# A change to a kernel

A Trainium2 kernel in raw Bass. Each change is traced through the code before it is run; then its result is given, and at the end why.

## The inputs

From the reference program:

~~~python
D_MODEL = 1024
BATCH = 1
SEQ = 512
DEPTH = 1
N_MIXERS = 4
MIX_WIDTH = 256
HEAD_DIM = 64
N_HEADS = 4
NORM_EPS = 1e-6
NEG_INF = -1e30
GDN_CONV = 4
GDN_CHUNK = 64
SG_CHUNK = 128
SG_GROUPS = 4
SG_GROUP_DIM = MIX_WIDTH // SG_GROUPS
RWKV_DECAY_RANK = 64
RWKV_A_RANK = 64
RWKV_GN_EPS = 64e-5
RW_WIDTH = 3 * MIX_WIDTH + RWKV_DECAY_RANK + RWKV_A_RANK
NSA_KV_DIM = HEAD_DIM
NSA_CMP_LEN = 32
NSA_CMP_STRIDE = 16
NSA_CMP_RATIO = NSA_CMP_LEN // NSA_CMP_STRIDE
NSA_CMP_HIDDEN = 64
NSA_SEL_BLOCK = 64
NSA_N_SEL = 8
NSA_FORCE_BONUS = 1e4
NSA_WINDOW = 256
NSA_Q_BLOCK = 128
NSA_SEL_Q_BLOCK = 64
IN_SPLITS = (
    3 * MIX_WIDTH,
    N_HEADS,
    N_HEADS,
    MIX_WIDTH,
    MIX_WIDTH,
    MIX_WIDTH,
    MIX_WIDTH,
    RW_WIDTH,
    MIX_WIDTH,
    MIX_WIDTH,
    6 * NSA_KV_DIM,
    3 * N_HEADS,
    MIX_WIDTH,
    N_MIXERS * D_MODEL,
)
IN_OFFSETS = tuple(sum(IN_SPLITS[: i + 1]) for i in range(len(IN_SPLITS) - 1))
D_IN = sum(IN_SPLITS)
DEPTH_2 = 2
def setup_inputs(seed=0):
    out = dict(first_inputs(seed))
    for name, value in second_inputs(seed + 1).items():
        if name != "x":
            out[name + "_2"] = value
    return out
def setup_inputs(seed=0):
    import zlib
    import numpy as np
    out = dict(_drawn_inputs(seed))
    spreads = {}
    factors = {'sg_ln_gain': 4.47,
     'sg_ln_bias': 8.0,
     'sg_b_s': 3.12,
     'rw_w_up': 5.35,
     'rw_a0': 5.534,
     'rw_k_k': 4.156,
     'rw_k_a': 4.079,
     'rw_gn_bias': 8.0,
     'nsa_cmp_pos': 6.628,
     'norm_mix_g_2': 8.0,
     'norm_mlp_g_2': 2.785,
     'qk_gain_a_2': 8.0,
     'lambda_a_2': 6.512,
     'subln_g_a_2': 8.0,
     'qk_gain_b_2': 8.0,
     'gate_bias_2': 8.0}
    for name, (base, spread) in spreads.items():
        noise = np.random.default_rng([zlib.crc32(name.encode()), seed]).standard_normal(out[name].shape)
        drawn = base * np.exp(spread * noise) if base else spread * noise
        out[name] = jnp.asarray(drawn.astype(out[name].dtype))
    for name, factor in factors.items():
        out[name] = (out[name] * factor).astype(out[name].dtype)
    return out
~~~

## The kernel

This version passes the check below. Parts that the changes do not touch are left out, as marked.

~~~python
import itertools
import math
import numpy as np
import concourse.bass as bass
import concourse.mybir as mybir
from concourse.alu_op_type import AluOpType as ALU
ACT = mybir.ActivationFunctionType
F32 = mybir.dt.float32
F32R = mybir.dt.float32r
I32 = mybir.dt.int32
AX_X = mybir.AxisListType.X
P = 128
T = 512
D = 1024
NT = T // P
ND = D // P
H = 4
E = 64
MIX = 256
EPS = 1e-6
# ... lines 21 to 27 left out
ROOTS_AT = ND * T + NT * 8 + 2 * NT * MIX + 6 * (T + 3) + 7 * (T + 1)
MASKS = 9 * P + 64
KINDS = ("gdn", "rwkv")
LN_AND_EXP = "natural_log_exp_and_others"
class Signal:
# ... lines 33 to 37 left out
    def one(self):
        self.count += 1
        return self.sem, 1
    def dma(self):
        self.count += 16
        return self.sem, 16
    def at(self, k):
        assert k > 0
        return self.sem, self.base + k
    def order_of(self, names):
        self.names = {n: j + 1 for j, n in enumerate(names)}
        assert len(self.names) == len(names)
    def step(self, name):
        assert self.names[name] == self.count - self.base + 1, (name, self.count - self.base)
        return self.one()
    def after(self, name):
        return self.sem, self.base + self.names[name]
    def all_of_stage(self, k):
        return self.sem, self.base + k
# ... lines 57 to 63 left out
def weight_plan(a):
    plan = []
    w = a["w_in"][0]
    for name, ranges in P1_CHUNKS.items():
        width, parts = p1_width(name), []
# ... lines 69 to 105 left out
class Weights:
    def __init__(self, nc, arrays):
        at = (nc.sbuf_base + 31) // 32 * 32
        self.ring = nc.alloc_sbuf_tensor("weight_ring", [P, RING, SLOT], F32)
# ... lines 110 to 118 left out
        def width(key):
# ... lines 120 to 124 left out
        self.before = [max([j for j in range(m) if self.hi_slot[j] == self.hi_slot[m]], default=None)
                       for m in range(len(self.in_parts))]
# ... lines 127 to 130 left out
        for n, (_, parts) in enumerate(self.plan):
            count[n % RING] += 16 * len(parts)
            self.need.append(count[n % RING])
    def take(self, pe, key, width):
        n = self.number[key]
        pe.wait_ge(self.landed[n % RING].sem, self.need[n])
        s = self.ring[:, n % RING, :]
        return s[:, 0:SLOT // width * width].rearrange("p (k c) -> p k c", c=width)
    def piece(self, q):
        m, j = q // PIECES_OF_CHUNK, q % PIECES_OF_CHUNK
        n, width = self.in_parts[m], self.widths[m]
        view = lambda s: s[:, 0:ND * width].rearrange("p (k c) -> p k c", c=width)
        rows = slice(j * ND // PIECES_OF_CHUNK, (j + 1) * ND // PIECES_OF_CHUNK)
        return n, m, [view(s)[:, rows, :] for s in (self.ring[:, n % RING, :], self.hi[self.hi_slot[m]][:],
                                                    self.lo[:, n % RING, :])]
    def split_hi(self, act):
        n, m, (w, hi, _) = self.piece(self.next_hi)
        if self.next_hi % PIECES_OF_CHUNK == 0:
            act.wait_ge(self.landed[n % RING].sem, self.need[n])
            if self.before[m] is not None:
                signal, value = self.released[self.in_parts[self.before[m]]]
                act.wait_ge(signal.sem, value)
        act.activation(hi, w, ACT.Copy).then_inc(self.hi_done, 1)
        self.next_hi += 1
    def split_lo(self, eng):
        n, m, (w, hi, lo) = self.piece(self.next_lo)
        eng.wait_ge(self.hi_done, self.next_lo + 1)
        eng.tensor_tensor(lo, w, hi.bitcast(F32), ALU.subtract).then_inc(self.lo_done, 1)
        self.next_lo += 1
# ... lines 160 to 164 left out
    def parts(self, key):
        n = self.number[key]
        m = self.in_parts.index(n)
        width = self.widths[m]
        view = lambda s: s[:, 0:ND * width].rearrange("p (k c) -> p k c", c=width)
        return view(self.hi[self.hi_slot[m]][:]), view(self.lo[:, n % RING, :])
    def wait_parts(self, pe, key, k):
        m = self.in_parts.index(self.number[key])
        if k % (ND // PIECES_OF_CHUNK) == 0:
            pe.wait_ge(self.lo_done, PIECES_OF_CHUNK * m + k * PIECES_OF_CHUNK // ND + 1)
    def release(self, signal):
        self.released.append((signal, signal.count))
    def feed(self, sp):
        limit = len(self.plan) if self.limit is None else self.limit
        while self.loaded < min(limit, len(self.released) + RING):
# ... lines 180 to 185 left out
            for view, offset, *among in self.plan[n][1]:
# ... lines 187 to 192 left out
                sp.dma_start(dst, view).then_inc(*self.landed[n % RING].dma())
            self.loaded += 1
PIECES_OF_CHUNK = 4
# ... lines 196 to 199 left out
PAR = {}
# ... lines 201 to 217 left out
class Squares:
    def __init__(self, kernel, gain=None):
        self.kernel, self.gain = kernel, gain
        place = lambda j, n: kernel.arena[:, SPLIT_AT - j * T:SPLIT_AT - (j - n) * T].rearrange("p (n t) -> p n t", t=T)
        self.rows = [place(4, 2)] + ([place(6, 2)] if gain else [])
        self.totals = [place(1, 1)[:, 0, :]] + ([place(2, 1)[:, 0, :]] if gain else [])
    def square(self, act, k, src):
        signals = self.kernel
        if k >= 2:
            act.wait_ge(*signals.squares_added.at(max(1, k - 2)))
        if self.gain:
            act.activation(self.rows[1][:, k % 2, :], src, ACT.Square, scale=self.gain(k)).then_inc(*signals.act_order.one())
        act.activation(self.rows[0][:, k % 2, :], src, ACT.Square).then_inc(*signals.row_squared.one())
    def add(self, dve, k):
        signals = self.kernel
        dve.wait_ge(*signals.row_squared.at(k + 1))
        if k >= 2:
            dve.wait_ge(*signals.squares_added.at(k - 1))
        for j in reversed(range(len(self.rows))):
            total = self.totals[j]
            ins = dve.tensor_tensor(total, self.rows[j][:, 0, :] if k == 1 else total, self.rows[j][:, k % 2, :], ALU.add)
            if j:
                ins.then_inc(*signals.dve_order.one())
        ins.then_inc(*signals.squares_added.one())
class Normalisation:
    def __init__(self, kernel, gain, shift, rs, dst, squares=None, first_mean=None):
# ... lines 244 to 250 stand in the diff
            ins = pe.matmul(k.bank[6 + j], k.ones[:], self.squares.totals[j], start=True, stop=True)
        ins.then_inc(*k.squares_summed.one())
    def mean(self, dve):
        k = self.kernel
        dve.wait_ge(*k.squares_summed.at(1))
        if self.first_mean is None:
            ins = dve.tensor_scalar(self.rs, k.bank[6], 1.0 / D, EPS, ALU.mult, ALU.add)
        else:
            dve.tensor_scalar(self.first_mean, k.bank[6], 1.0 / D, EPS, ALU.mult, ALU.add).then_inc(*k.mean_first.one())
            dve.wait_ge(*k.mean_first.at(1))
            ins = dve.scalar_tensor_tensor(self.rs, self.first_mean, EPS * D, k.bank[7], ALU.mult, ALU.add)
        ins.then_inc(*k.mean_done.one())
    def root(self, act):
        k = self.kernel
        act.wait_ge(*k.mean_done.at(1))
        act.activation(self.rs, self.rs, ACT.Ln, scale=1.0 if self.first_mean is None else 1.0 / D)\
           .then_inc(*k.log_done.one())
        act.wait_ge(*k.log_done.at(1))
        act.activation(self.rs, self.rs, ACT.Exp, scale=-0.5).then_inc(*k.root_done.one())
    def first_root(self, act):
        k, mean = self.kernel, self.first_mean
        act.activation(mean, mean, ACT.Ln).then_inc(*k.log_done.one())
# ... lines 273 to 279 stand in the diff
    def vector(self, dve):
        for k in range(ND):
            self.vector_row(dve, k)
    def vector_and_second(self, dve, second, behind=None):
        for k in range(ND + 2):
            if k < ND:
                self.vector_row(dve, k)
            if k >= 2:
                second(k - 2)
            if behind is not None:
                behind(k)
# ... lines 291 to 307 left out
class Modulation:
# ... lines 309 to 318 left out
        self.hi, self.ones = rounded[:, 1024:1536], rounded[:, 1536:1536 + P]
# ... lines 320 to 334 left out
    def load(self, eng):
        k, q = self.kernel, self.loads
        c, half = q // 2, q % 2
        if q >= 2:
            eng.wait_ge(*k.ada_used.at(q - 1))
        eng.dma_start(self.w[:, half], columns(self.source, 512 * c, 512, 4 * half, 4)).then_inc(*k.ada_landed[half].dma())
        self.loads += 1
# ... lines 342 to 359 left out
    def scalar(self, act, n):
        k = self.kernel
        if n == 0:
            act.activation(self.ones, k.ones[:], ACT.Copy).then_inc(*k.mod_ones.one())
# ... lines 364 to 391 left out
        for _ in range(self.steps(n)):
# ... lines 393 to 415 left out
        for j, (at, name) in enumerate(((8, "norm_mix_g_2"), (32, "norm_mlp_g_2"))):
# ... lines 417 to 420 left out
    def __init__(self, kernel, squares, by_class=False):
        self.kernel, self.squares = kernel, squares
# ... lines 423 to 436 left out
class Turns:
# ... lines 438 to 447 left out
    def load(self, eng):
# ... lines 449 to 474 left out
        seq = kernel.order(dve, kernel.dve_order)
# ... lines 476 to 521 left out
class Reach:
# ... lines 523 to 529 left out
    def take(self):
        kernel = self.kernel
        self.lam, self.lsum = kernel.take(2, 2, 2, E), kernel.take(4)
        self.place, self.above = kernel.take(1), kernel.take(3)
    def load(self, eng):
        kernel = self.kernel
        a, landed = kernel.a, kernel.params_landed
        for l in range(2):
            eng.dma_start(kernel.subln[:, l, :], a["subln_g_a_2"][l:l + 1].broadcast_to([P, P])).then_inc(*landed.dma())
            eng.dma_start(self.lam[:, l], a["lambda_a_2"][l:l + 1].rearrange("l a e -> l (a e)")
                          .broadcast_to([P, 4 * E])).then_inc(*landed.dma())
    def scalar(self, act):
        kernel = self.kernel
        act.wait_ge(*kernel.lam_summed.at(1))
        act.activation(self.lsum, self.lsum, ACT.Exp).then_inc(*kernel.lam_done.one())
# ... lines 545 to 553 left out
    def vector(self, dve):
        kernel = self.kernel
        LAM = [0.8 - 0.6 * math.exp(-0.3 * l) for l in range(2)]
        seq = kernel.order(dve, kernel.dve_order)
# ... lines 558 to 576 left out
        dve.wait_ge(*kernel.params_landed.all_of_stage(16 * 4))
# ... lines 578 to 602 left out
    def first_result(self, dve, k):
        kernel = self.kernel
        x, gain = kernel.xT[:, k, :], kernel.par[:, PAR["final_gain"] + k:PAR["final_gain"] + k + 1]
        dve.scalar_tensor_tensor(x, x, gain, kernel.first_roots, ALU.mult, ALU.mult).then_inc(*kernel.dve_order.one())
class Kernel:
    def __init__(self, nc, arrays, out):
        self.nc, self.a, self.out = nc, arrays, out
        Signal.everyone = []
        self.w = Weights(nc, arrays)
        self.banks = nc.alloc_psum_tensor("bank", [P, 8, 512], F32)
        self.bank = [self.banks[:, b, :] for b in range(8)]
        sb = self.sb
        self.xT = sb("xT", [P, ND, T])
        h_at = (nc.sbuf_base + 31) // 32 * 32
        self.hT = sb("hT", [P, ND, T])
        self.ident = sb("ident", [P, P])
        self.ones = sb("ones", [P, P])
        self.par = sb("par", [P, PAR_N])
        at = (nc.sbuf_base + 31) // 32 * 32
        self.arena = sb("arena", [P, ARENA])
# ... lines 623 to 629 left out
                        for j, p in enumerate(("hi", "lo"))]
        self.w.hi = [part(f"chunk_hi_{j}", [SLOT], at + 4 * (CHUNKS_AT + (1 - j) * SLOT)) for j in range(2)]
        self.first_hi = part("first_h_hi", [ND, T], at)
        self.w.hi += [part(f"first_chunk_hi_{j}", [SLOT], at + 4 * (ARENA - (2 - j) * SLOT)) for j in range(2)]
# ... lines 634 to 639 stand in the diff
        self.act_order = Signal(nc, "act_order")
        self.dve_order = Signal(nc, "dve_order")
        self.pool_order = Signal(nc, "pool_order")
        self.act_ready = Signal(nc, "act_ready")
        self.dve_ready = Signal(nc, "dve_ready")
# ... lines 645 to 651 left out
        self.row_squared, self.squares_added = Signal(nc, "row_squared"), Signal(nc, "squares_added")
# ... lines 653 to 678 left out
    def take(self, *dims):
        n = math.prod(dims)
        v = self.arena[:, self.top:self.top + n]
        self.top += n
        assert self.top <= ARENA, (self.top, ARENA)
        if len(dims) == 1:
            return v
        names = "abcd"[:len(dims)]
        return v.rearrange(f"p ({' '.join(names)}) -> p {' '.join(names)}",
                           **{names[j]: dims[j] for j in range(1, len(dims))})
    def end_stage(self, name):
        for s in Signal.everyone:
            s.base = s.count
        if name == STOP:
            with self.nc.Block() as block:
                @block.sync
                def _(sp):
                    for s in self.w.landed:
                        sp.wait_ge(*s.all())
            raise Stop
    def order(self, eng, signal):
        def seq(ins):
            ins.then_inc(*signal.one())
            eng.wait_ge(*signal.all())
        return seq
    def load(self):
        nc, a = self.nc, self.a
# ... lines 706 to 711 stand in the diff
                seq = self.order(pool, self.pool_order)
                pool.memset(self.ones[:], 1.0).then_inc(*self.pool_order.one())
                seq(pool.memset(self.ident[:], 0.0))
                pool.affine_select(out=self.ident[:], in_=self.ident[:], compare_op=ALU.not_equal, fill=1.0,
                                   base=0, pattern=[[-1, P]], channel_multiplier=1).then_inc(*self.pool_ready.one())
# ... lines 717 to 724 stand in the diff
                    ins.then_inc(*self.mm_done.one())
                pe.wait_ge(*self.params_landed.all_of_stage(16 * len(PAR_ROWS)))
                pe.wait_ge(*self.evac_dve.at(1))
                n = PAR_SPLIT
                pe.transpose(self.bank[0][:, 0:n], rows[0:n, 0, :], self.ident[0:n, 0:n])
                m = PAR_N - PAR_SPLIT
                pe.transpose(self.bank[0][:, n:n + m], rows[0:m, 1, :],
                             self.ident[0:m, 0:m]).then_inc(*self.mm_done.one())
            @block.vector
            def _(dve):
# ... lines 735 to 740 stand in the diff
            def _(act):
                for name, n in PAR_ROWS:
                    c0 = PAR[name]
                    half, r = (0, c0) if c0 < PAR_SPLIT else (1, c0 - PAR_SPLIT)
                    v = a[name]
                    while len(v.shape) > 1:
# ... lines 747 to 804 stand in the diff
        self.after_ys = self.top
        self.ab = self.take(NT, 8)
        self.z_gdn = self.take(NT, MIX)
# ... lines 808 to 810 left out
        assert self.top == ROOTS_AT
# ... lines 812 to 821 left out
        mean, rstd = self.take(NT, H), self.take(NT, H)
        assert self.top <= ARENA - 2 * SLOT
        self.top = after_inputs
# ... lines 825 to 850 left out
        square = acc.rearrange("p a t -> p (a t)").rearrange("p (i c) -> p i c", i=NT)
        layer_dve, layer_act = self.att.mixed, self.att.copied
        layer_dve.order_of(["mean0", "mean", "centred", "sq", "var0", "var", "normed0", "normed1", "normed", "tables"])
        layer_act.order_of(["tanh", "root"])
        qkvT, rwT = self.qkvT, self.rwT
        convolved, shifted = {6 + c: c for c in range(6)}, {12 + c: c for c in range(7)}
        self.mixed_dve.order_of([("conv", c) for c in range(6)] + [("shift", c) for c in range(7)])
        self.mixed_act.order_of([("silu", c) for c in range(6)])
        NB = 8
        h, h_first, h_split, norm = (self.first_hi, self.split_h[1]), self.shifted, self.pool_ready, self.norm
# ... lines 861 to 873 left out
        by_act = list(itertools.accumulate(kind == "tokens" for _, kind, *_ in tiles))
        last = [t + 1 == len(tiles) or tiles[t + 1][0] != tiles[t][0] for t in range(len(tiles))]
        place = [sum(x[0] == tile[0] for x in tiles[:t]) for t, tile in enumerate(tiles)]
# ... lines 877 to 882 stand in the diff
                    if t >= NB:
                        if by_dve[t - NB]:
                            pe.wait_ge(*self.evac_dve.at(by_dve[t - NB]))
# ... lines 886 to 899 left out
                                                stop=k == ND - 1 and b_ == 1)
                    ins.then_inc(*self.mm_done.one())
                    if last[t]:
# ... lines 903 to 909 stand in the diff
                        self.w.split_hi(act)
                    if t - 2 in convolved:
                        c = convolved[t - 2]
# ... lines 913 to 915 left out
                    if (name, i) == ("zz", 1):
                        act.wait_ge(*self.mixed_dve.after(("shift", 6)))
                        act.activation(rwT[0:E, 6, 1:], rwT[0:E, 6, 1:], ACT.Tanh).then_inc(*layer_act.step("tanh"))
                        act.activation(self.cond, self.par[:, PAR["c_2"]:PAR["c_2"] + ND], ACT.Silu)\
                           .then_inc(*self.act_order.one())
                    if (name, i, kind) == ("ab", 1, "tokens"):
                        act.preload_act_table_set(LN_AND_EXP)
                        act.wait_ge(*layer_dve.after("var"))
                        act.activation(rstd, rstd, ACT.Ln).then_inc(*self.act_order.one())
                        act.wait_ge(*self.act_order.all())
                        act.activation(rstd, rstd, ACT.Exp, scale=-0.5).then_inc(*layer_act.step("root"))
                    if kind == "features":
                        continue
                    act.wait_ge(*self.mm_done.at(t + 1))
                    if name in ("ab", "keys"):
                        act.wait_ge(*self.evac_dve.at(by_dve[t]))
# ... lines 932 to 934 left out
                    elif name == "zz":
                        act.activation(self.sg[:, i, 512:], out[:, 0:MIX], ACT.Silu).then_inc(*self.act_order.one())
# ... lines 937 to 942 left out
                for t, (name, kind, i, lo, n) in enumerate(tiles):
                    if name == "keys" and kind == "tokens":
                        act.activation(self.ns[:, i, TM_NG:TM_NG + 12], self.bank[t % NB][:, E:E + 12], ACT.Sigmoid)\
                           .then_inc(*self.act_order.one())
            @block.vector
            def _(dve):
# ... lines 949 to 955 stand in the diff
                    dve.wait_ge(*self.evac_dve.at(c + 1))
                    if c >= 2:
                        dve.wait_ge(*self.mixed_act.after(("silu", c - 2)))
# ... lines 959 to 966 left out
                def shift(c):
                    dve.wait_ge(*self.pool_order.at(2))
                    dve.wait_ge(*self.evac_dve.at(8 + c + 1))
# ... lines 970 to 978 left out
                def normalise():
# ... lines 980 to 996 left out
                    dve.wait_ge(*layer_act.after("root"))
# ... lines 998 to 1017 left out
                for t, (name, kind, i, lo, n) in enumerate(tiles):
# ... lines 1019 to 1027 left out
                    if kind == "features":
                        dve.wait_ge(*self.mm_done.at(t + 1))
                        dve.tensor_copy(features[name][i], out[:]).then_inc(*self.evac_dve.one())
                    elif name == "ab":
                        dve.wait_ge(*self.mm_done.at(t + 1))
                        dve.tensor_copy(self.ab[:, i, :], out[:, 0:8]).then_inc(*self.dve_order.one())
                        dve.tensor_copy(self.ns[:, i, TM_VS:TM_VS + E], out[:, 8 + MIX:n]).then_inc(*self.evac_dve.one())
                    elif name == "keys":
                        dve.wait_ge(*self.mm_done.at(t + 1))
                        dve.tensor_copy(self.ns[:, i, TM_VW:TM_VW + E], out[:, 0:E]).then_inc(*self.evac_dve.one())
            @block.gpsimd
            def _(pool):
# ... lines 1040 to 1043 left out
                pool.wait_ge(*self.mm_done.at(28))
# ... lines 1045 to 1088 left out
    def attention(self, name, units, groups, parts=1, beside=None):
        nc = self.nc
        keep = self.top
# ... lines 1092 to 1111 left out
        with nc.Block() as block:
            @block.tensor
            def _(pe):
# ... lines 1115 to 1153 left out
                def sums(n, u):
# ... lines 1155 to 1228 left out
            def _(sp):
                self.w.feed(sp)
        self.top = keep
        self.end_stage(name)
    def preparations(self):
# ... lines 1234 to 1241 left out
        at = ARENA - MASKS
# ... lines 1243 to 1257 left out
        keep = self.top
# ... lines 1259 to 1279 left out
        with nc.Block() as block:
# ... lines 1281 to 1299 left out
            def _(pool):
                pool.wait_ge(*self.sg_landed.all())
                pool.affine_select(out=w_rows, in_=w_rows, compare_op=ALU.is_ge, fill=0.0, base=0,
                                   pattern=[[0, H], [-1, P]], channel_multiplier=1)\
                    .then_inc(*pool_done.step("w_rows"))
# ... lines 1305 to 1341 left out
            def _(dve):
# ... lines 1343 to 1379 left out
                for g in range(H):
                    dve.wait_ge(*mm.after(f"mixed{g // 2}"))
                    cols = slice(g * E, (g + 1) * E)
# ... lines 1383 to 1397 left out
        self.top = keep
        self.end_stage("preparations")
    def sparse_attention(self):
# ... lines 1401 to 1406 left out
        for i in range(NT):
            qs = [self.nsa_qT[half(h % 2), h // 2, i * P:(i + 1) * P] for h in range(H)]
            kinds = [(0, 0, None), (1, 0, TM_VS), (2, max(0, i - 2), TM_VW)]
            for kind, b0, vcol in kinds:
                g = len(groups)
                part_of[g] = q
                for h in range(H):
# ... lines 1414 to 1422 left out
                    units.append(dict(parts=[part], values=values, group=g,
                                      cols=(h * E, h * E + values[0].shape[-1])))
# ... lines 1425 to 1428 left out
                def take_out(dve, seq, bank, i=i, kind=kind, g=g):
                    q0 = part_of[g]
                    y = self.y_nsa[:, i, :].rearrange("p (h e) -> p h e", h=H)
                    sums = bank[:, 0:MIX].rearrange("p (h e) -> p h e", h=H)
# ... lines 1433 to 1448 left out
        self.top = self.after_mixer_inputs
    def masks(self, pool):
        CH = 64
        seq = self.order(pool, self.pool_order)
# ... lines 1453 to 1481 left out
    def operands(self):
# ... lines 1483 to 1486 left out
        hT = self.hT[:, :, :].rearrange("p k t -> p (k t)")
# ... lines 1488 to 1490 left out
        sq = ring[:, 2 * D:4 * D]
# ... lines 1492 to 1504 left out
        tm.update(B=kk, A=A, R=ec, K=en)
# ... lines 1506 to 1511 left out
        gc, ssk, mean = (self.take(NT * H) for _ in range(3))
# ... lines 1513 to 1534 left out
        with nc.Block() as block:
            @block.tensor
            def _(pe):
# ... lines 1538 to 1543 left out
                def sums(mask, b0):
                    for j in range(2):
                        ins = pe.matmul(self.bank[b0 + j].rearrange("p (i c) -> p i c", i=2), mask,
                                        self.wa[:, 2 * j:2 * j + 2, 0:MIX], start=True, stop=True)
                    return ins
# ... lines 1549 to 1726 left out
                did(dve.tensor_reduce(mean, per_head(b), AX_X, ALU.add), "mean")
# ... lines 1728 to 1743 left out
            def _(sp):
                self.w.feed(sp)
        self.end_stage("operands")
    def inverse(self, kind, buffers, bank0):
# ... lines 1748 to 1757 left out
        bank = [self.bank[bank0 + j] for j in range(2)]
        both = self.banks[:, bank0:bank0 + 2, :]
# ... lines 1760 to 1768 left out
        order = [(s, c) for s in range(H) for c in range(2)]
# ... lines 1770 to 1829 left out
        def scalar(act, i):
# ... lines 1831 to 1846 left out
            for c in range(2):
                ins = act.activation(U[i % 2][rows(c), :], bank[c][rows(c), 0:H * CH], ACT.Copy,
                                     scale=1.0 if gdn else -1.0)
# ... lines 1850 to 1853 left out
        def vector(dve, i):
# ... lines 1855 to 1861 left out
            if gdn:
                D = halves(ins_["D"][:, i, :])
# ... lines 1864 to 1905 left out
    def scan(self, kind, buffers, bank0):
# ... lines 1907 to 1912 left out
        S, Sd, Un, y, square = (buffers[n] for n in ("S", "Sd", "Un", "y", "square"))
        post, mean = buffers["post"], buffers["mean"]
# ... lines 1915 to 2050 left out
    def recurrences(self):
# ... lines 2052 to 2054 left out
        for n, kind in enumerate(KINDS):
# ... lines 2056 to 2061 left out
            buffers.update(S=[state[:, 0:P], state[:, P:]], Sd=more[:, 0:P], post=more[:, P:P + H],
                           mean=more[:, P + H:P + 2 * H])
# ... lines 2064 to 2073 left out
            def _(pe):
                side_by_side(0, pe)
            @block.scalar
            def _(act):
                act.preload_act_table_set(LN_AND_EXP)
                side_by_side(1, act)
            @block.vector
            def _(dve):
                side_by_side(2, dve)
            @block.sync
            def _(sp):
                self.w.feed(sp)
        self.top = self.after_mixer_inputs
        self.end_stage("rwkv")
    def split_products(self, name, tiles, inputs, norm=None, guest=None, tail=None, beside=None):
# ... lines 2089 to 2092 left out
        pieces = []
# ... lines 2094 to 2124 left out
        with nc.Block() as block:
            @block.scalar
            def _(act):
# ... lines 2128 to 2132 left out
                for n in range(len(pieces) + PIECES + (tail is not None)):
                    if guest:
                        guest.scalar(act, n)
                    if n < len(pieces):
# ... lines 2137 to 2141 left out
                        for j, (src, hi, _) in enumerate(splits(n)):
                            if norm is not None and t == 0 and j:
                                act.wait_ge(*norm.ready(k0 + j - 1))
# ... lines 2145 to 2206 left out
            def _(sp):
                if beside is not None:
                    beside.load(sp)
                self.w.feed(sp)
# ... lines 2211 to 2213 left out
    def gated_sum(self, name, mixT, plan, inputs, norm=None, guest=None):
# ... lines 2215 to 2227 left out
                def add(e, seq, ps, c=c, j=j, buf=buf):
                    if j == 0:
                        return e.tensor_tensor(mixT[:, c, :], ps, gates[:, buf, :], ALU.mult)
                    seq(e.tensor_tensor(self.scratch[:], ps, gates[:, buf, :], ALU.mult))
                    return e.tensor_tensor(mixT[:, c, :], mixT[:, c, :], self.scratch[:], ALU.add)
# ... lines 2233 to 2235 left out
        self.split_products(name, tiles, inputs, norm, guest)
        self.top -= 2 * T
    def merge(self):
# ... lines 2239 to 2249 left out
            return branches
        inputs = {0: self.by_k(self.hT, self.split_h)}
        for i in range(4):
# ... lines 2253 to 2258 stand in the diff
        self.top = 0
        turns = Turns(self)
        assert self.top <= self.after_ys
        self.top = before
        col = lambda k: self.par[:, PAR["final_gain"] + k:PAR["final_gain"] + k + 1]
        tail = RowTail(self, Squares(self, col), by_class=True)
        assert self.top <= SPLIT_AT - 8 * T
        self.add_products("out", lambda c: ("out", c), mixT, None, tail, turns)
        self.top = turns.end
        return tail.squares
    def add_products(self, name, key, srcT, scale, tail, beside=None):
        tiles = []
        for c in range(ND):
            k_ = key(c // 4)
            def add(e, seq, ps, c=c):
                x = self.xT[:, c, :]
                if scale is None:
                    by_class = lambda v: v.rearrange("p (m c) -> p c m", c=NT)
                    if c >= 2:
                        e.wait_ge(*self.turned_over.at(c - 1))
                    to = tail.by_class[:, c % 2, :].rearrange("p (c m) -> p c m", c=NT)
                    return e.tensor_tensor(to, by_class(ps), by_class(x), ALU.add)
                return e.scalar_tensor_tensor(x, ps, scale(c), x, ALU.mult, ALU.add)
# ... lines 2282 to 2288 left out
    def queries_keys(self, name, chunks, l, kind, norm=None):
        width = 512
        nc = self.nc
        keep = self.top
        G, NC_ = width // E, width // P
        R = E // 4 // 2
        raw, sq = self.take(3, width), self.obT
# ... lines 2296 to 2309 left out
        with nc.Block() as block:
# ... lines 2311 to 2339 left out
            def _(act):
                def copy(n, c, i):
# ... lines 2342 to 2346 left out
                    act.activation(raw[:, n % 3, :], self.bank[n % 3][:, 0:width], ACT.Copy)\
                       .then_inc(*self.x_landed.one())
                    act.activation(sq[:, n % 2, :], self.bank[n % 3][:, 0:width], ACT.Square)\
                       .then_inc(*squared.one())
                def root(n, c, i):
                    act.wait_ge(*summed.at(n + 1))
                    act.activation(ss[:, n % 3, :], ss[:, n % 3, :], ACT.Ln).then_inc(*self.x_landed.one())
                    act.wait_ge(*self.x_landed.all())
                    act.activation(ss[:, n % 3, :], ss[:, n % 3, :], ACT.Exp, scale=-0.5).then_inc(*rooted.one())
                def empty(n, c, i):
# ... lines 2357 to 2359 left out
                    for j, which in enumerate(chunks[c][1]):
# ... lines 2361 to 2364 left out
                        if j < NC_ - 1:
                            ins.then_inc(*self.x_landed.one())
# ... lines 2367 to 2384 left out
            def _(dve):
                seq = self.order(dve, self.dve_order)
                tt = dve.tensor_tensor
                def sums(n, c, i):
                    dve.wait_ge(*squared.at(n + 1))
                    seq(dve.tensor_reduce(ss[:, n % 3, :], grp(sq[:, n % 2, :]), AX_X, ALU.add))
                    dve.tensor_scalar(ss[:, n % 3, :], ss[:, n % 3, :], 1.0 / E, EPS, ALU.mult, ALU.add)\
                       .then_inc(*summed.one())
                def scale(n, c, i):
# ... lines 2394 to 2413 left out
                def second(k):
                    dve.wait_ge(*h_first.at(k + 1))
                    norm.second_part(dve, h[0][:, k, :], h[1][:, k, :], k).then_inc(*h_split.one())
                def piece(k):
                    if k in (2, 4, 6):
                        self.w.split_lo(dve)
# ... lines 2420 to 2427 left out
            def _(sp):
                self.w.feed(sp)
        self.top = keep
        self.end_stage(name)
    def values(self, name, chunks, moves=None, beside=None):
# ... lines 2433 to 2440 left out
        with nc.Block() as block:
            @block.tensor
            def _(pe):
                for n, (c, i) in enumerate(units):
                    key, width, _ = chunks[c]
# ... lines 2446 to 2491 left out
            def _(sp):
                if beside is not None:
                    beside.load(sp)
                self.w.feed(sp)
                for i in range(NT if moves else 0):
                    sp.wait_ge(*emptied(i))
                    for dst, src in moves(i):
                        sp.dma_start(dst, src).then_inc(*self.moved.dma())
                if moves:
                    sp.wait_ge(*self.moved.all())
        self.end_stage(name)
    def differential(self, l):
        oaT = self.oaT
        keep = self.top
# ... lines 2506 to 2517 left out
        self.top = after_values
# ... lines 2519 to 2521 left out
        for i in range(NT):
            for half in range(2):
# ... lines 2524 to 2535 left out
                def take_out(dve, seq, bank, i=i, half=half, g=g):
                    sums = self.row_sum[:, 8 * g:8 * g + 8].rearrange("p (h c) -> p h c", c=2)[:, :, 0]
# ... lines 2538 to 2544 left out
        sq = self.take(2, D)
# ... lines 2546 to 2581 left out
            def _(pe):
                for i in range(NT):
                    pe.wait_ge(*self.dve_ready.at(NT + i + 1))
                    for h in range(ND):
                        ins = pe.transpose(self.bank[h][:, i * P:(i + 1) * P], o[:, i, h * P:(h + 1) * P],
                                           self.ident[:])
                        if i == NT - 1:
                            ins.then_inc(*self.mm_done.one())
            @block.sync
            def _(sp):
                self.w.feed(sp)
        self.top = keep
        self.end_stage(f"oa{l}")
    def dilated(self, l):
        nc = self.nc
        obT = self.obT
        keep = self.top
# ... lines 2599 to 2663 left out
            def _(act):
                act.activation(ln, self.row_sum, ACT.Ln).then_inc(*self.act_ready.step("ln"))
                act.wait_ge(*self.mm_done.after("far"))
                for c in range(2):
                    act.activation(far_T[:, c, :], self.bank[4 + c][:], ACT.Copy).then_inc(*self.act_ready.step(f"far{c}"))
                act.wait_ge(*self.dve_ready.after("less"))
                act.activation(share[0:H, :], share[0:H, :], ACT.Sigmoid).then_inc(*self.act_ready.step("share"))
# ... lines 2671 to 2691 left out
            def _(sp):
                self.w.feed(sp)
        self.top = keep
        self.end_stage(f"ob{l}")
    def layer(self, l):
        mod = lambda part: (lambda k: self.mods[:, l, 8 * part + k:8 * part + k + 1])
        gain = lambda j: (lambda k: self.gains[:, l, j, k:k + 1])
        keep = self.top
        self.norm = Normalisation(self, gain(0), mod(0), self.scratch[:], self.hT, self.squares)
# ... lines 2701 to 2712 left out
        squares = Squares(self)
        self.add_products(f"out{l}", lambda c: ("out", l, c), mixT, mod(2), RowTail(self, squares))
        self.top = keep
        self.norm = Normalisation(self, gain(1), mod(3), self.scratch[:], self.hT, squares)
        self.mlp(l, mod(5))
        self.top = keep
    def mlp(self, l, gate):
        nc = self.nc
        relu = self.take(2, T)
        square = self.take(2, T)
        guest = Modulation(self, 1, lambda t: 2, (1, 2, 3, 4)) if l == 0 else None
        self.squares = squares = Squares(self) if l == 0 else None
# ... lines 2725 to 2733 left out
        with nc.Block() as block:
            @block.scalar
            def _(act):
# ... lines 2737 to 2749 left out
                for k in range(ND):
                    self.norm.first_part(act, hs[0][:, k, :], k).then_inc(*hi_done.one())
# ... lines 2752 to 2771 left out
            def _(dve):
# ... lines 2773 to 2784 left out
                def second(k):
                    dve.wait_ge(*hi_done.at(k + 2))
                    self.norm.second_part(dve, hs[0][:, k, :], hs[1][:, k, :], k).then_inc(*lo_done.one())
# ... lines 2788 to 2833 left out
            def _(sp):
                self.w.feed(sp)
        self.end_stage(f"down{l}")
    def store(self):
        nc = self.nc
        y = self.take(NT, D)
        with nc.Block() as block:
            @block.tensor
            def _(pe):
                for n in range(8):
                    i, half = n // 2, n % 2
                    for k in range(4):
                        ins = pe.transpose(self.bank[n][:, k * P:(k + 1) * P],
                                           self.xT[:, 4 * half + k, i * P:(i + 1) * P], self.ident[:])
                    ins.then_inc(*self.mm_done.one())
            @block.vector
            def _(dve):
                for n in range(8):
                    dve.wait_ge(*self.mm_done.at(n + 1))
                    dve.tensor_copy(y[:, n // 2, n % 2 * 512:n % 2 * 512 + 512], self.bank[n][:])\
                       .then_inc(*self.evac_dve.one())
            @block.sync
            def _(sp):
                for i in range(NT):
                    sp.wait_ge(*self.evac_dve.at(2 * i + 2))
                    sp.dma_start(self.out[0].rearrange("(m c) d -> c m d", c=NT)[i], y[:, i, :]).then_inc(*self.stored.dma())
# ... lines 2860 to 2868 stand in the diff
        self.operands()
        self.w.limit = None
        self.recurrences()
        self.top = self.after_ys
        self.squares = self.merge()
# ... lines 2874 to 2884 left out
_INS = ['x', 'norm_gain', 'w_in', 'gdn_conv', 'gdn_a_log', 'gdn_dt_bias', 'gdn_norm', 'sg_ln_gain', 'sg_ln_bias',
# ... lines 2886 to 2903 left out
~~~

## The check

Each version is built for the chip and then run in the instruction-level simulator with its race detector on. The run must end, and the outputs must be finite and agree with the reference within bounds. A version can fail by a data race, a semaphore race, a deadlock, NaN or inf, wrong values, a read of memory that it has not written, or a refusal by the build. The simulator fills memory that was never written with NaN and refuses most reads of bytes that still belong to an earlier tile.

## Change 1, to the kernel above

~~~diff
--- before.py
+++ after.py
@@ -244,7 +244,7 @@
         self.kernel = kernel
         self.gain, self.shift, self.rs, self.dst, self.xT = gain, shift, rs, dst, kernel.xT
         self.scaled, self.shifted = kernel.scaled, kernel.shifted
-        self.squares, self.first_mean = squares, first_mean
+        self.squares, self.first_mean, self.open = squares, first_mean, True
     def sums(self, pe):
         k = self.kernel
         for j in reversed(range(len(self.squares.totals))):
@@ -273,7 +273,7 @@
         act.wait_ge(*k.log_done.at(2))
         act.activation(mean, mean, ACT.Exp, scale=-0.5).then_inc(*k.root_done.one())
     def vector_row(self, dve, k):
-        if k == 0 and self.squares is not None:
+        if k == 0 and self.open:
             dve.wait_ge(*self.kernel.root_done.at(1))
         dve.scalar_tensor_tensor(self.dst[:, k, :], self.xT[:, k, :], self.gain(k), self.rs, ALU.mult, ALU.mult)\
            .then_inc(*self.scaled.one())
@@ -634,6 +634,7 @@
         self.top = 0
         self.params_landed = Signal(nc, "params_landed")
         self.x_landed = Signal(nc, "x_landed")
+        self.x_parts = [Signal(nc, f"x_part_landed_{j}") for j in range(4)]
         self.mm_done = Signal(nc, "mm_done")
         self.evac_act = Signal(nc, "evac_act")
         self.evac_dve = Signal(nc, "evac_dve")
@@ -706,6 +707,9 @@
         keep = self.top
         x_tm = self.take(NT, D)
         rows = self.take(2, P)
+        PARTS = 4
+        width = D // PARTS
+        squares = Squares(self)
         with nc.Block() as block:
             @block.gpsimd
             def _(pool):
@@ -717,8 +721,9 @@
             @block.tensor
             def _(pe):
                 pe.wait_ge(*self.pool_ready.at(1))
-                pe.wait_ge(*self.x_landed.all_of_stage(16))
                 for k in range(ND):
+                    if k % (ND // PARTS) == 0:
+                        pe.wait_ge(*self.x_parts[k * PARTS // ND].at(16))
                     for i in range(NT):
                         ins = pe.transpose(self.bank[k][:, i * P:(i + 1) * P], x_tm[:, i, k * P:(k + 1) * P],
                                            self.ident[:])
@@ -735,6 +740,9 @@
                 for k in range(ND):
                     dve.wait_ge(*self.mm_done.at(k + 1))
                     dve.tensor_copy(self.xT[:, k, :], self.bank[k][:]).then_inc(*self.evac_dve.one())
+                    if k >= 2:
+                        squares.add(dve, k - 1)
+                squares.add(dve, ND - 1)
                 dve.wait_ge(*self.mm_done.at(ND + 1))
                 dve.tensor_copy(self.par[:], self.bank[0][:, 0:PAR_N]).then_inc(*self.evac_dve.one())
             @block.scalar
@@ -747,58 +755,20 @@
                         v = v.rearrange("a b -> (a b)") if len(v.shape) == 2 else v.rearrange("a b c -> a (b c)")
                     act.dma_start(rows[r:r + n, half, :], v.rearrange("(r q) -> r q", q=P))\
                        .then_inc(*self.params_landed.dma())
+                act.preload_act_table_set(LN_AND_EXP)
+                for k in range(ND):
+                    act.wait_ge(*self.evac_dve.at(k + 1))
+                    squares.square(act, k, self.xT[:, k, :])
             @block.sync
             def _(sp):
-                sp.dma_start(x_tm, a["x"][0].rearrange("(i p) d -> p i d", p=P)).then_inc(*self.x_landed.dma())
+                for j in range(PARTS):
+                    cols = slice(j * width, (j + 1) * width)
+                    sp.dma_start(x_tm[:, :, cols], a["x"][0].rearrange("(i p) d -> p i d", p=P)[:, :, cols])\
+                      .then_inc(*self.x_parts[j].dma())
                 self.w.feed(sp)
         self.top = keep
         self.end_stage("load")
-    def rms(self, name, gain, rs):
-        nc = self.nc
-        keep = self.top
-        sq, total = self.take(ND, T), self.take(T)
-        self.norm = Normalisation(self, gain, None, rs, self.hT)
-        pieces = PIECES_OF_CHUNK
-        self.act_ready.order_of([("square", k) for k in range(ND)] + ["root"])
-        self.dve_ready.order_of(["total", "mean"])
-        with nc.Block() as block:
-            @block.scalar
-            def _(act):
-                act.preload_act_table_set(LN_AND_EXP)
-                for k in range(ND):
-                    act.activation(sq[:, k, :], self.xT[:, k, :], ACT.Square).then_inc(*self.act_ready.step(("square", k)))
-                for _ in range(pieces):
-                    self.w.split_hi(act)
-                seq = self.order(act, self.act_order)
-                act.wait_ge(*self.dve_ready.after("mean"))
-                seq(act.activation(rs, rs, ACT.Ln))
-                act.activation(rs, rs, ACT.Exp, scale=-0.5).then_inc(*self.act_ready.step("root"))
-            @block.tensor
-            def _(pe):
-                pe.wait_ge(*self.dve_ready.after("total"))
-                pe.matmul(self.bank[0][:], self.ones[:], total, start=True, stop=True).then_inc(*self.mm_done.one())
-            @block.vector
-            def _(dve):
-                seq = self.order(dve, self.dve_order)
-                dve.wait_ge(*self.act_ready.after(("square", 1)))
-                ins = dve.tensor_tensor(total, sq[:, 0, :], sq[:, 1, :], ALU.add)
-                for k in range(2, ND):
-                    seq(ins)
-                    dve.wait_ge(*self.act_ready.after(("square", k)))
-                    ins = dve.tensor_tensor(total, total, sq[:, k, :], ALU.add)
-                ins.then_inc(*self.dve_ready.step("total"))
-                for _ in range(pieces // 2):
-                    self.w.split_lo(dve)
-                dve.wait_ge(*self.mm_done.at(1))
-                dve.tensor_scalar(rs, self.bank[0][:], 1.0 / D, EPS, ALU.mult, ALU.add)\
-                   .then_inc(*self.dve_ready.step("mean"))
-                for _ in range(pieces - pieces // 2):
-                    self.w.split_lo(dve)
-            @block.sync
-            def _(sp):
-                self.w.feed(sp)
-        self.top = keep
-        self.end_stage(name)
+        return squares
     def first_projection(self):
         nc, a = self.nc, self.a
         self.ysT = self.take(8, T)
@@ -877,6 +847,7 @@
         with nc.Block() as block:
             @block.tensor
             def _(pe):
+                norm.sums(pe)
                 for t, (name, kind, i, lo, n) in enumerate(tiles):
                     key = ("p1", name)
                     w = self.w.parts(key)
@@ -903,7 +874,11 @@
                         self.w.release(self.mm_done)
             @block.scalar
             def _(act):
+                self.w.split_hi(act)
+                norm.root(act)
                 for k in range(ND):
+                    if k % 2 == 0 and k < ND - 2:
+                        self.w.split_hi(act)
                     norm.first_part(act, h[0][:, k, :], k).then_inc(*h_first.one())
                 for t, (name, kind, i, lo, n) in enumerate(tiles):
                     if self.w.next_hi < self.w.pieces_until(("p1", name), place[t] + 1):
@@ -949,7 +924,12 @@
                 def second(k):
                     dve.wait_ge(*h_first.at(k + 1))
                     norm.second_part(dve, h[0][:, k, :], h[1][:, k, :], k).then_inc(*h_split.one())
-                norm.vector_and_second(dve, second)
+                def piece(k):
+                    if k in (2, 4, 6):
+                        self.w.split_lo(dve)
+                norm.mean(dve)
+                self.w.split_lo(dve)
+                norm.vector_and_second(dve, second, piece)
                 seq = self.order(dve, self.dve_order)
                 def convolve(c):
                     dve.wait_ge(*self.pool_order.at(1))
@@ -2253,6 +2233,7 @@
             inputs[2 * i + 1] = self.by_k(ysT, y)[2 * i:2 * i + 2]
         keep = self.top
         guest = Modulation(self, 0, lambda n: 2 if n % 8 == 7 else 1, (2, 3, 5, 7))
+        self.norm.open = False
         self.gated_sum("merge", mixT, plan, inputs, self.norm, guest)
         self.top = keep
         before = self.top
@@ -2860,9 +2841,9 @@
                 sp.wait_ge(*self.stored.all())
         self.end_stage("store")
     def build(self):
-        self.load()
+        squares = self.load()
         col = lambda name: (lambda k: self.par[:, PAR[name] + k:PAR[name] + k + 1])
-        self.rms("rms1", col("norm_gain"), self.arena[:, ROOTS_AT:ROOTS_AT + T])
+        self.norm = Normalisation(self, col("norm_gain"), None, self.arena[:, ROOTS_AT:ROOTS_AT + T], self.hT, squares)
         self.first_projection()
         self.preparations()
         self.sparse_attention()
~~~

### Trace

1. Hunks in order.
- `Normalisation.__init__` gains `self.open = True`.
- `vector_row` now tests `self.open` rather than `squares is not None`.
- There are four new signals, `x_parts`.
- `load` creates `Squares(self)`.
- PE waits per quarter of x.
- DVE interleaves `squares.add`.
- ACT preloads the table and squares `xT`.
- SP issues four DMAs of 256 columns.
- `rms` is removed and `load` returns `squares`.
- `first_projection` gains `norm.sums` (bank 6), `norm.root`, `norm.mean`, four `split_hi` and four `split_lo`.
- `merge` sets `self.norm.open = False`.
- `build` makes the norm with `rs` at `ROOTS_AT`.

2. x loading. Part j covers columns 256j to 256j+255. PE waits at k = 0, 2, 4, 6 on `x_parts[k * PARTS // ND]`, which is 0, 1, 2, 3. Transposes k and k+1 read columns 128k to 128k+255, exactly that part. Each part has its own semaphore, and `.at(16)` is base 0 plus 16, the full count of one DMA. The Trainium skill's DMA page says only the full 16 means all data landed, and that two DMAs in flight sharing one semaphore can satisfy a wait early. Neither problem arises here.

3. Does the PE still have the identity? `pe.wait_ge(*self.pool_ready.at(1))` stands before the loop. The other PE waits, for params and `evac_dve.at(1)`, remain before bank 0 is reused.

4. Squares on ACT. Square k waits `evac_dve.at(k + 1)`, and the DVE copy of row k is increment k+1, since the parameter copy comes after the loop. Buffer k%2:
- k=2 overwrites row 0, read by add(1), and waits `squares_added.at(1)`.
- k=3 overwrites row 1, also read by add(1), and waits `at(1)`.
- k=4 overwrites row 0, read by add(2), and waits `at(2)`.
- k=7 waits `at(5)`, and add(5) read row 1.
Add(k) is increment k, so each overwrite is ordered.

5. Squares on DVE. add(1) waits `row_squared.at(2)` and reads both rows. add(2) waits `row_squared.at(3)` and `squares_added.at(1)`, which covers the same-engine read of `total`. add(7) waits 8 and 6. With no gain there is one total and no `dve_order` increment.

6. Can load lock up? DVE copies 0, 1, 2, then add(1) needs square 1, which needs copy 1. Copy 3 follows, then add(2) needs square 2, which needs copy 2 and add(1). At the end add(7) needs square 7, which needs copy 7 and add(5). Every need points backwards. The parameter copy sits after add(7) and no square depends on it.

7. Placement of rows and totals. `x_tm` and `rows` take 0 to 4351. Squares take `SPLIT_AT - 2048` to `SPLIT_AT - 1025` and the total takes `SPLIT_AT - 512` to `SPLIT_AT - 1` (in elements, rows being `place(4, 2)`). `SPLIT_AT` is left out, but `merge` asserts `self.top <= SPLIT_AT - 8 * T` with `turns` and earlier tiles below. With `after_ys` at 4096 as the restored lower region, `SPLIT_AT` is at least 8192 if top is at or above `after_ys`, so the lowest row is 6144 or more, above 4351.

8. Correction to step 7: rows end at `SPLIT_AT - 2T`, so they span `SPLIT_AT - 2048` to `SPLIT_AT - 1025` inclusive; the conclusion does not change.

9. Is the total intact when PE reads it in `first_projection`? The stage boundary comes between. Early writers there are pool padding, the first `split_hi` into a `first_chunk_hi` slot at `ARENA - 2 * SLOT` or above, and `mean` into `rs`. `mean` waits `squares_summed.at(1)`, so even an overlap with `rs` would be ordered. Lines fixing `SPLIT_AT` against `ARENA - 2 * SLOT`, and the pool lines 1040 to 1043, are left out, so disjointness there cannot be proved.

10. Root chain. PE: matmul to bank 6, `squares_summed` 1. DVE: `mean` writes `rs`, `mean_done` 1. ACT: Ln on `rs`, `log_done.at(1)`, then Exp, `root_done` 1. DVE row 0 waits `root_done.at(1)` because `open` is True. Formula and scale (1/D, EPS, exponent -0.5) equal those of the removed `rms`, and `first_mean` is None so bank 7 is not used. Squaring and adding keep the same order.

11. Could tile 6 write bank 6 while `mean` reads it? PE needs operands for tile 0 first. They come from `first_part` and `second_part`, which follow scaled rows, which follow `root_done`, which follows `mean`. `wait_parts` also needs `lo_done` at 1, and that `split_lo` is issued after `mean`. The PE waits on h sit in omitted lines 886 to 899, which the diff does not alter.

12. Pieces. ACT does `split_hi` once, then at k = 0, 2, 4: four in total. DVE does `split_lo` once, then at k = 2, 4, 6: four. `rms` did four of each, so `next_hi` and `next_lo` enter the tile loops as 4, as before. DVE order at k=2: row 2, `second(0)` waits `h_first` 1, piece waits `hi_done` 2. ACT issued hi 2 before `first_part(0)`. At k=4 it needs hi 3, issued before `first_part(2)`; at k=6 it needs hi 4, before `first_part(4)`. Before that, `split_lo` 1 needs hi 1, which ACT issues ahead of `root`. No cycle appears.

13. Weight arrival: `split_hi` piece 0 waits `landed` with `need[0]`. The feed in `load` already issues up to RING chunks, and `before[0]` is None. Losing the `rms` feed removes no needed load, because nothing was released there.

14. Among the waits lost with `rms`: its act_ready and dve_ready names, `mm_done.at(1)`, and its stage boundary. The new chain supplies `squares_summed` and `mean_done`. `norm.sums` does not touch `mm_done`, so `mm_done.at(t + 1)` for tiles keeps its meaning. `x_landed` loses 16 counts, but later uses go through `.one()` and `.all()`.

15. `merge` recomputes h with the same norm, where squares is now set. Would row 0 wait for a second root that never comes? `self.norm.open = False` precedes `gated_sum`, so it skips the wait as before; `rs` is ordered by stage ends. Layer norms are new objects with `open` True and non-None squares, which matches the old condition. Any other test of `norm.squares` in omitted lines cannot be seen.

16. Operands: fp32 matmul of [P,128] by [P,512] fills one bank; DVE takes one PSUM input. These are legal.

17. Weighing: the riskiest new access is the PE read of the total beside the early `split_hi` and pool writes. The bank 6 read is closed by `dve.wait_ge(*k.squares_summed.at(1))` and the dependence of tile 0 on the root. Arena constants remain the unseen part. No printed line gives a fault, so the forecast is a pass.

Verdict before the run: it passes the check (chance of passing: 84 in 100).

### Result

The version passed the check. It also gave the right result on a Trainium2 chip.

## Why change 1 passed

A near version failed with a data race:

~~~text
PsumBankConflict: PSUM bank conflict (core 0): Activation READ(bank) and the earlier DVE READ(bank) both use PSUM bank 0, partitions 0-31, and nothing orders them: the earlier instruction is DVE instruction #1 and engine Activation is only synchronized with DVE instructions through #0.
Prior Instruction I-119 : DVE TensorCopy wait:S[mm_done]>=1 out=[dt.float32@xT_set:[[4096, 128], [1, 512]]] in=[dt.float32@bank_set:[[4096, 128], [1, 512]]]  update:S[evac_dve]++1
[cut]
~~~

From that version to this one:

~~~diff
--- before.py
+++ after.py
@@ -731,5 +731,4 @@
                 pe.wait_ge(*self.params_landed.all_of_stage(16 * len(PAR_ROWS)))
                 pe.wait_ge(*self.evac_dve.at(1))
-                pe.wait_ge(*self.row_squared.at(1))
                 n = PAR_SPLIT
                 pe.transpose(self.bank[0][:, 0:n], rows[0:n, 0, :], self.ident[0:n, 0:n])
@@ -759,6 +758,6 @@
                 act.preload_act_table_set(LN_AND_EXP)
                 for k in range(ND):
-                    act.wait_ge(*self.mm_done.at(k + 1))
-                    squares.square(act, k, self.bank[k][:])
+                    act.wait_ge(*self.evac_dve.at(k + 1))
+                    squares.square(act, k, self.xT[:, k, :])
             @block.sync
             def _(sp):
~~~

The easiest break is ACT's new squaring loop beside the DVE copies out of PSUM. In the near version ACT waited `self.mm_done.at(k + 1)` and read `self.bank[k][:]`. The DVE copy `dve.tensor_copy(self.xT[:, k, :], self.bank[k][:])` starts on that same count. At k = 0 both engines read bank 0 with nothing between them. The message names the copy (`wait:S[mm_done]>=1`, reading `bank_set`) and an Activation read of bank 0; the Activation is likely the first square.

The rule comes from both the message and the Trainium skill's PSUM page: two different engines may not access one bank and quadrant at once, two reads included. The page measured wrong data and an error for it on trn2; the near version's chip run is not shown.

Here ACT waits `self.evac_dve.at(k + 1)` and squares `self.xT[:, k, :]`. The copy has finished, and the operand lies in SBUF, so ACT leaves PSUM altogether. Bank 0 then has one reader before PE rewrites it for the parameters, and `pe.wait_ge(*self.evac_dve.at(1))` covers that reader. The dropped `row_squared` wait had guarded ACT's read of the bank and is no longer needed.

The trace in hindsight. The forecast was right. Step 4 decided it by finding that square k waits `evac_dve.at(k + 1)`, though only as write before read: it never stated that ACT and DVE reads of one PSUM bank also conflict, the near version's fault. Step 3 named the wait before bank 0 is reused. No step's finding is false, but step 8 calls itself a correction and only repeats the bounds step 7 gave. Recounted: squares at k = 2, 3, 4, 7 wait 1, 1, 2, 5; four `split_hi` and four `split_lo` match. Steps 7, 9, 11, 13 and 15 leaned partly on left-out lines (`SPLIT_AT`, the pool code, the PE waits, slot choice, other uses of `squares`). The pass settles those doubts for this version as run.

To carry over. When a second engine starts to use results that another engine copies out of PSUM, check that both do not wait on the producing matmul alone and read one bank together; have it wait for the copy and read the SBUF result.
